# A change to a kernel

A Trainium2 kernel in Tile. Each change is traced through the code before it is run; then its result is given, and at the end why.

## The reference

~~~python
import math
import jax, jax.numpy as jnp
from jax import lax
import numpy as np
D_MODEL = 1024
BATCH = 1
SEQ = 1024
DEPTH = 1
DEC_BATCH = 1
DEC_SEQ = 1024
PAST_LEN = 128
D_MIX = D_MODEL
MLA_HEADS = 4
NOPE_DIM = 128
ROPE_DIM = 64
V_DIM = 128
QK_DIM = NOPE_DIM + ROPE_DIM
Q_LORA = 256
KV_LORA = 128
ROPE_THETA = 10000.0
Q_BLOCK = 128
MLA_WIDTH = MLA_HEADS * V_DIM
FOURIER_WIDTH = D_MIX - MLA_WIDTH
F_GROUPS = 8
F_GROUP_DIM = FOURIER_WIDTH // F_GROUPS
D_IN = Q_LORA + KV_LORA + ROPE_DIM + FOURIER_WIDTH
D_FF = int(math.ceil(8 * D_MODEL / 3 / 256) * 256)
N_MOD = 6
EPS = 1e-6
kernel_name = "hybrid_mla_fnet_adaln_encoder"
def rmsnorm(x, g):
    xf = x.astype(jnp.float32)
    y = xf * lax.rsqrt(jnp.mean(xf * xf, axis=-1, keepdims=True) + EPS)
    return (y * g.astype(jnp.float32)).astype(x.dtype)
def rope_tables(seq):
    pos = jnp.arange(seq, dtype=jnp.float32)
    inv = 1.0 / (ROPE_THETA ** (jnp.arange(0, ROPE_DIM, 2, dtype=jnp.float32) / ROPE_DIM))
    ang = pos[:, None] * inv[None, :]
    return jnp.cos(ang), jnp.sin(ang)
def apply_rope(x, cos, sin):
    half = ROPE_DIM // 2
    xf = x.astype(jnp.float32)
    x1, x2 = xf[..., :half], xf[..., half:]
    out = jnp.concatenate([x1 * cos - x2 * sin, x2 * cos + x1 * sin], axis=-1)
    return out.astype(x.dtype)
def mla_group(q_lat, kv_lat, k_pe, g_q_lat, w_uq, g_kv_lat, w_ukv):
    b, s, _ = q_lat.shape
    cos, sin = rope_tables(s)
    q = (rmsnorm(q_lat, g_q_lat) @ w_uq).reshape(b, s, MLA_HEADS, QK_DIM)
    q_nope, q_pe = q[..., :NOPE_DIM], q[..., NOPE_DIM:]
    q_pe = apply_rope(q_pe, cos[:, None, :], sin[:, None, :])
    kv = (rmsnorm(kv_lat, g_kv_lat) @ w_ukv).reshape(b, s, MLA_HEADS, NOPE_DIM + V_DIM)
    k_nope, v = kv[..., :NOPE_DIM], kv[..., NOPE_DIM:]
    k_pe = apply_rope(k_pe, cos, sin)
    scale = 1.0 / math.sqrt(QK_DIM)
    nb = s // Q_BLOCK
    qn = q_nope.reshape(b, nb, Q_BLOCK, MLA_HEADS, NOPE_DIM).transpose(1, 0, 2, 3, 4)
    qp = q_pe.reshape(b, nb, Q_BLOCK, MLA_HEADS, ROPE_DIM).transpose(1, 0, 2, 3, 4)
    def attend(args):
        qn_b, qp_b = args
        sc = (jnp.einsum('bqhd,bkhd->bhqk', qn_b, k_nope)
              + jnp.einsum('bqhr,bkr->bhqk', qp_b, k_pe)).astype(jnp.float32) * scale
        p = jax.nn.softmax(sc, axis=-1).astype(v.dtype)
        return jnp.einsum('bhqk,bkhd->bqhd', p, v)
    o = lax.map(attend, (qn, qp))
    return o.transpose(1, 0, 2, 3, 4).reshape(b, s, MLA_WIDTH)
def fourier_group(f_in, w_four):
    b, s, _ = f_in.shape
    f = f_in.reshape(b, s, F_GROUPS, F_GROUP_DIM).astype(jnp.float32)
    fr = jnp.real(jnp.fft.fft2(f, axes=(1, 3), norm='ortho')).astype(f_in.dtype)
    out = jnp.einsum('bsgc,gcd->bsgd', fr, w_four)
    return out.reshape(b, s, FOURIER_WIDTH)
def layer(x, c, w_ada, b_ada, g_mix, w_in, g_q_lat, w_uq, g_kv_lat, w_ukv, w_four,
          w_out, g_ffn, w_gate, w_up, w_down):
    mod = jax.nn.silu(c) @ w_ada + b_ada
    sh1, sc1, ga1, sh2, sc2, ga2 = [m[:, None, :] for m in jnp.split(mod, N_MOD, axis=-1)]
    h = rmsnorm(x, g_mix) * (1.0 + sc1) + sh1
    z = h @ w_in
    o1 = Q_LORA
    o2 = o1 + KV_LORA
    o3 = o2 + ROPE_DIM
    q_lat, kv_lat, k_pe, f_in = z[..., :o1], z[..., o1:o2], z[..., o2:o3], z[..., o3:]
    y_mla = mla_group(q_lat, kv_lat, k_pe, g_q_lat, w_uq, g_kv_lat, w_ukv)
    y_four = fourier_group(f_in, w_four)
    mix = jnp.concatenate([y_mla, y_four], axis=-1) @ w_out
    x = x + ga1 * mix
    h2 = rmsnorm(x, g_ffn) * (1.0 + sc2) + sh2
    ffn = (jax.nn.silu(h2 @ w_gate) * (h2 @ w_up)) @ w_down
    return x + ga2 * ffn
def setup_inputs(seed: int = 0) -> dict:
    key = jax.random.key(seed)
    ks = jax.random.split(key, 24)
    f32 = jnp.float32
    def nrm(k, shape, fan_in, mult=1.0):
        return jax.random.normal(k, shape, f32) * (mult * fan_in ** -0.5)
    def gain(k, shape):
        return 1.0 + 0.05 * jax.random.normal(k, shape, f32)
    return {
        "x_prompt": jax.random.normal(ks[0], (BATCH, SEQ, D_MODEL), f32),
        "x_sample": jax.random.normal(ks[1], (DEC_BATCH, DEC_SEQ, D_MODEL), f32),
        "c_prompt": jax.random.normal(ks[2], (BATCH, D_MODEL), f32),
        "c_sample": jax.random.normal(ks[3], (DEC_BATCH, D_MODEL), f32),
        "w_ada": nrm(ks[4], (DEPTH, D_MODEL, N_MOD * D_MODEL), D_MODEL, 0.5),
        "b_ada": 0.02 * jax.random.normal(ks[5], (DEPTH, N_MOD * D_MODEL), f32),
        "g_mix": gain(ks[6], (DEPTH, D_MODEL)),
        "w_in": nrm(ks[7], (DEPTH, D_MODEL, D_IN), D_MODEL),
        "g_q_lat": gain(ks[8], (DEPTH, Q_LORA)),
        "w_uq": nrm(ks[9], (DEPTH, Q_LORA, MLA_HEADS * QK_DIM), Q_LORA),
        "g_kv_lat": gain(ks[10], (DEPTH, KV_LORA)),
        "w_ukv": nrm(ks[11], (DEPTH, KV_LORA, MLA_HEADS * (NOPE_DIM + V_DIM)), KV_LORA),
        "w_four": nrm(ks[12], (DEPTH, F_GROUPS, F_GROUP_DIM, F_GROUP_DIM), F_GROUP_DIM),
        "w_out": nrm(ks[13], (DEPTH, D_MIX, D_MODEL), D_MIX),
        "g_ffn": gain(ks[14], (DEPTH, D_MODEL)),
        "w_gate": nrm(ks[15], (DEPTH, D_MODEL, D_FF), D_MODEL),
        "w_up": nrm(ks[16], (DEPTH, D_MODEL, D_FF), D_MODEL),
        "w_down": nrm(ks[17], (DEPTH, D_FF, D_MODEL), D_FF),
        "g_final": gain(ks[18], (D_MODEL,)),
    }
def reference(x_prompt, x_sample, c_prompt, c_sample, w_ada, b_ada, g_mix, w_in, g_q_lat,
              w_uq, g_kv_lat, w_ukv, w_four, w_out, g_ffn, w_gate, w_up, w_down, g_final):
    def trunk(x, c):
        for l in range(DEPTH):
            x = layer(x, c, w_ada[l], b_ada[l], g_mix[l], w_in[l], g_q_lat[l], w_uq[l],
                      g_kv_lat[l], w_ukv[l], w_four[l], w_out[l], g_ffn[l], w_gate[l],
                      w_up[l], w_down[l])
        return rmsnorm(x, g_final)
    y_prompt = trunk(x_prompt, c_prompt)
    y_sample = trunk(x_sample, c_sample)
    return (y_prompt, y_sample)
_drawn_inputs = setup_inputs
def setup_inputs(seed=0):
    import zlib
    import numpy as np
    out = dict(_drawn_inputs(seed))
    spreads = {}
    factors = {'b_ada': 2.799,
     'g_mix': 6.41,
     'g_q_lat': 8.0,
     'w_uq': 3.144,
     'g_kv_lat': 8.0,
     'g_ffn': 3.898}
    for name, (base, spread) in spreads.items():
        noise = np.random.default_rng([zlib.crc32(name.encode()), seed]).standard_normal(out[name].shape)
        drawn = base * np.exp(spread * noise) if base else spread * noise
        out[name] = __import__('jax').numpy.asarray(drawn.astype(out[name].dtype))
    for name, factor in factors.items():
        out[name] = (out[name] * factor).astype(out[name].dtype)
    return out
~~~

## The kernel

This version passes the check below. Parts that the changes do not touch are left out, as marked.

~~~python
import functools
import math
from contextlib import ExitStack
import numpy as np
import concourse.bass as bass
import concourse.tile as tile
from concourse import mybir
from concourse.masks import make_identity
from concourse._compat import with_exitstack
F32 = mybir.dt.float32
F32R = mybir.dt.float32r
BF16 = mybir.dt.bfloat16
# ... lines 13 to 17 left out
P = 128
D = 1024
N = 1024
NC = D // P
HEADS = 4
# ... lines 23 to 26 left out
KVL = 128
# ... lines 28 to 44 left out
NT = 514
NX = 2 * (NCOS + NNYQ)
@with_exitstack
def hybrid_encoder_kernel(ctx: ExitStack, tc: tile.TileContext, a: dict):
    nc = tc.nc
    here = {}
    def rd(t):
        return t.bitcast(F32)
    def split(hi, lo, src):
        here["a"] = nc.scalar.copy(hi, src).ins
        here["v"] = nc.vector.tensor_tensor(out=lo, in0=src, in1=rd(hi), op=ALU.subtract).ins
# ... lines 56 to 58 left out
    def behind():
        st = ExitStack()
        st.enter_context(tc.issue_after(here["a"]))
        st.enter_context(tc.issue_after(here["v"]))
        return st
# ... lines 64 to 67 left out
    const = ctx.enter_context(tc.tile_pool(name="const", bufs=1))
    tiny = ctx.enter_context(tc.tile_pool(name="tiny", bufs=4))
    dram = ctx.enter_context(tc.tile_pool(name="dram", bufs=1, space=DRAM))
    ident = const.tile([P, P], F32, name="ident")
    make_identity(nc, ident)
    identr = const.tile([P, P], F32R, name="identr")
    nc.vector.tensor_copy(identr, ident)
# ... lines 75 to 96 left out
    ga_d = dram.tile([P, 512], F32, name="ga_d")
# ... lines 98 to 103 left out
    lat_d = [[dram.tile([P, 4, N], F32, name=f"lat_d{s}{i}") for i in range(2)] for s in range(2)]
    ckv_d = [[dram.tile([P, 8, KVL], F32, name=f"ckv_d{s}{i}") for i in range(2)] for s in range(2)]
# ... lines 106 to 118 left out
    def mod_vecs(mr, bank, bT, gT, bcol, gi, sv, shv):
        pt = bank().rearrange("p (a b) -> p a b", a=4)
        for c in range(4):
            nc.tensor.transpose(pt[:, c, :], mr[:, c * P : (c + 1) * P], ident)
# ... lines 123 to 128 left out
    zpool = ExitStack()
# ... lines 130 to 135 left out
    with ExitStack() as st:
        p1b = st.enter_context(ExitStack())
        w2 = p1b.enter_context(tc.tile_pool(name="p1b", bufs=1, side="right", reuse_waits="tile"))
        w = st.enter_context(tc.tile_pool(name="p1", bufs=1, reuse_waits="tile"))
        pp = st.enter_context(tc.tile_pool(name="p1_ps", bufs=8, space=PSUM, reuse_waits="tile"))
        def bank():
            return pp.tile([P, 512], F32, tag="b", name="bank")
        def xtile():
            return w2.tile([P, D], F32, tag="x", name="xt", bufs=4)
        def stile(name):
            return w.tile([P, 512], F32, tag="sk", name=name, bufs=3)
        wuqT = w.tile([P, HEADS, QL], F32, tag="hh0", name="wuqT")
        wq = w2.tile([P, 4, 512], F32, tag="wada", name="wq", bufs=2).rearrange("p a b -> p (a b)")[:, :1536].rearrange("p (a b) -> p a b", a=2)
# ... lines 149 to 155 left out
        lw = w.tile([P, 4, P], F32, name="lw")
        zoc = [w.tile([P, NC, ZOW], F32R, name=f"zoc{i}") for i in range(2)]
        pk = w.tile([P, 2, KVL], F32, tag="kv", name="pk", bufs=2).rearrange("p a b -> p (a b)")[:, :211]
# ... lines 159 to 166 left out
        def wada_tile():
            return w2.tile([P, 4, 512], F32, tag="wada", name="wada", bufs=2)
# ... lines 169 to 175 left out
        def mod_mm(key, c, wt):
            if c == 0:
                mods[key] = bank()
            for n, j in enumerate((2, 3, 0, 1)):
                with tc.issue_after(here["m"]) if n else ExitStack():
                    here["m"] = nc.tensor.matmul(
                        mods[key][32 * j : 32 * j + 32, :], scT[:, c, :], wt[:, j, :], start=(c == 0), stop=(c == NC - 1)).ins
        def mod_row(key):
            mr = stile("modrow")
            nc.vector.tensor_copy(mr, mods.pop(key))
            return mr
# ... lines 187 to 193 left out
        def fold_q(wukT):
            for h in range(HEADS):
                ps = bank().rearrange("p (a b) -> p a b", a=4)
                for c in range(2):
                    nc.tensor.matmul(ps[:, c, :], wuqT[:, h, c * P : (c + 1) * P], wukT[:, h, :], start=True, stop=True)
                    nc.vector.scalar_tensor_tensor(
                        out=wq[:, c, h * P : (h + 1) * P], in0=ps[:, c, :], scalar=gq[:, c : c + 1], in1=gkvr,
# ... lines 201 to 205 left out
        def fold_out(h, wo2, wuvT, outs):
            for g in range(2):
                gs = slice(512 * g, 512 * g + 512)
                ps = bank()
                nc.tensor.matmul(ps, wuvT[:, h, :], wo2[:, h % 2, gs], start=True, stop=True)
                nc.vector.tensor_scalar(out=outs[g], in0=ps, scalar1=gq[:, 2:3], scalar2=None, op0=ALU.mult)
                folded.append((wo_d[:, h, gs], outs[g]))
# ... lines 213 to 216 left out
        def small_weights():
            w4 = w.tile([P, 4, 2, GD], F32, tag="gah0", name="w4")
            nc.sync.dma_start(w4, a["w4"])
            for b in range(2):
                pr = slice(64 * b, 64 * b + 64)
                for k, op in enumerate((ALU.add, ALU.subtract)):
                    nc.vector.tensor_tensor(out=lw[pr, :, 64 * k + 32 * b : 64 * k + 32 * b + 32], in0=w4[pr, :, 0, 0:32],
                                            in1=w4[pr, :, 1, 0:32], op=op)
                nc.vector.tensor_copy(lw[pr, :, 64 + 32 * b], w4[pr, :, 0, 32])
        def extras():
# ... lines 227 to 232 left out
            wo4 = []
            for c in range(NC):
                if c + 1 < NC:
                    nxt = mod_load(c + 1, cols1, wada_tile())
                else:
                    wo4.append(wo_load(2, wada_tile().rearrange("p a b -> p (a b)").rearrange("p (a b) -> p a b", a=2)))
                    bga = stile("bga")
                    nc.sync.dma_start(bga, a["bga"])
                mod_mm(1, c, wt)
                wt = nxt
# ... lines 243 to 251 stand in the diff
                gs = slice(512 * g, 512 * g + 512)
                ga = [w.tile([P, 512], F32, tag=f"gah{s}", name="gah") for s in range(2)]
                for s in range(2):
                    nc.sync.dma_start(ga[s], ga_d[32 * g + s, :].partition_broadcast(P))
                yield
                for c in range(4):
# ... lines 258 to 265 stand in the diff
                        nc.sync.dma_start(wm_d[s][:, c, gs], so)
                        if k == 1:
                            nc.sync.dma_start(
                                wn_d[NNYQ * s : NNYQ * s + NNYQ, gs].rearrange("(k r) n -> r k n", k=3)[4 * i : 4 * i + 4],
                                so[0:97:32, :].unsqueeze(1).broadcast_to([4, 3, 512]))
                    if c % 2 == 1:
                        yield
            yield
        def wz_load(i, t):
            t = t[:, : 4 * DZ].rearrange("p (a b) -> p a b", a=4)
# ... lines 276 to 280 left out
        def prep_wcs(i, wf):
            ps = bank().rearrange("p (a b) -> p a b", a=4)
            for p in range(4):
                nc.tensor.matmul(ps[:, p, :], wf[:, p, (i % 2) * P : (i % 2 + 1) * P], c2, start=True, stop=True)
            for v, sl in ((ps[:, :, 0:64], slice(0, NCOS)), (ps[:, :, 64:128], slice(NZC, NCS))):
# ... lines 286 to 288 left out
                nc.vector.tensor_tensor(out=l, in0=v, in1=rd(h), op=ALU.subtract)
            v = ps[:, :, 64:128:32].unsqueeze(1).broadcast_to([P, 3, 4, 2])
# ... lines 291 to 293 left out
            nc.vector.tensor_tensor(out=l, in0=v, in1=rd(h), op=ALU.subtract)
        pairs = [(s, j) for s in range(2) for j in range(4)]
        st1 = {}
        def x_load(k):
            s, j = pairs[k]
            st1["x", k] = [xtile() for _ in range(2)]
            for u in range(2):
                nc.sync.dma_start(st1["x", k][u], xs[s][rows(j, u), :])
        def xt_load(k):
            s, j = pairs[k]
            st1["hf", k] = w.tile([P, NC, 2, P], F32, tag=("hh0", "hl0")[k % 2], name="xT")
            nc.sync.dma_start(st1["hf", k], a[f"xt{s}"][j].rearrange("p (c u t) -> p c u t", c=NC, u=2))
        def norm(k):
            if ("x", k) not in st1:
                x_load(k)
            ms = tiny.tile([P, 2], F32, name="ms")
            xt = st1["x", k]
            for u in range(2):
                t = xt[u]
                jk = w.tile([P, D], BF16, tag="junk", name="junk", bufs=1)
                nc.scalar.activation(jk, t, AF.Square, scale=1.0 / 32.0, accum_out=ms[:, u : u + 1])
            r = rstd(ms, 2)
            if k > 1:
                st1["r", k] = r
                return
            for u in range(2):
                nc.vector.tensor_scalar(out=xt[u], in0=xt[u], scalar1=r[:, u : u + 1], scalar2=None, op0=ALU.mult)
        def scale_t(k):
            s, j = pairs[k]
            hf = st1["hf", k]
            r = st1.pop(("r", k))
            rr = bank()[:, : 2 * P]
            for u in range(2):
                nc.tensor.transpose(rr[:, u * P : u * P + P], r[:, u : u + 1].broadcast_to([P, P]), ident)
            for g in range(4):
                h = hf[:, 2 * g : 2 * g + 2].rearrange("p c u t -> p c (u t)")
# ... lines 330 to 333 left out
        def flip(k, g):
            s, j = pairs[k]
            if g == 0:
                st1["hf", k] = w2.tile([P, NC, 2, P], F32, tag="hf", name="hf", bufs=1)
                if k == 0:
                    st1["hh", k] = w.tile([P, NC, 2, P], F32R, tag="hh0", name="hh")
                    st1["hl", k] = w.tile([P, NC, 2, P], F32R, tag="hl0", name="hl")
            hf, xt = st1["hf", k], st1["x", k]
            pt = bank().rearrange("p (c u t) -> p c u t", c=2, u=2)
            for c in range(2):
                for u in range(2):
                    cc = 2 * g + c
                    nc.tensor.transpose(pt[:, c, u, :], xt[u][:, cc * P : (cc + 1) * P], ident)
            for c in range(2):
                cc = 2 * g + c
                if k == 0 and cc == 1:
                    nc.vector.tensor_scalar(out=hf[:, cc], in0=pt[:, c], scalar1=s1[s][:, cc : cc + 1],
                                            scalar2=sh1[s][:, cc : cc + 1], op0=ALU.mult, op1=ALU.add)
                    continue
                nc.scalar.activation(hf[:, cc], pt[:, c], AF.Identity, bias=sh1[s][:, cc : cc + 1], scale=s1[s][:, cc : cc + 1])
            if k == 0:
                gs = slice(2 * g, 2 * g + 2)
                split(st1["hh", k][:, gs], st1["hl", k][:, gs], hf[:, gs])
        def evenodd(k, root=None):
            hf = st1.pop(("hf", k))
            eo = []
            if k % 2 == 1:
                both = [w.tile([P, 2, NC, P], F32R, tag=f"h{t}1", name=f"eo{t}") for t in "hl"]
            for i, op in enumerate((ALU.add, ALU.subtract)):
                f = w.tile([P, NC, P], F32, tag="eo", name="eo", bufs=1)
                if k % 2 == 1:
                    fh, fl = both[0][:, i], both[1][:, i]
                else:
                    fh = w.tile([P, NC, P], F32R, tag=f"eoh{i}", name="eoh", bufs=1)
                    fl = w.tile([P, NC, P], F32R, tag=f"eol{i}", name="eol", bufs=1)
                for g in range(2):
                    gs = slice(4 * g, 4 * g + 4)
                    with tc.issue_after(root) if root is not None and i == 1 else ExitStack():
                        nc.gpsimd.tensor_tensor(out=f[:, gs], in0=hf[:, gs, 0, :], in1=hf[:, gs, 1, :], op=op)
                    split(fh[:, gs], fl[:, gs], f[:, gs])
                eo.append((fh, fl))
            st1["eo", k] = eo
        def zproj(k, u):
            hh, hl_ = st1["hh", k], st1["hl", k]
            pz = bank()
            for c in range(NC):
                mm3(pz[:, :DZ], hh[:, c, u, :], hl_[:, c, u, :], wz_h[:, c, :], wz_l[:, c, :], c == 0, c == NC - 1)
            z_out(k, u, pz, stile("lat"))
        def zboth(k, between):
            eo = st1["eo", k]
            pz = [bank() for _ in range(2)]
            for i in range(2):
                for c in range(NC):
                    mm3(pz[i][:, :DZ], eo[i][0][:, c, :], eo[i][1][:, c, :], wz_h[:, c, :], wz_l[:, c, :], c == 0, c == NC - 1)
                if i == 0:
                    between()
# ... lines 390 to 397 stand in the diff
                                               op0=ALU.mult, op1=ALU.add)
            for u in range(2):
                z_out(k, u, sk[u], sk[u])
        def z_out(k, u, pz, sk):
            s, j = pairs[k]
            ti = 4 * u + j
            jk = w.tile([P, D], BF16, tag="junk", name="junk", bufs=1)
            mz = tiny.tile([P, 2], F32, name="mz")
            nc.scalar.activation(jk[:, :QL], pz[:, :QL], AF.Square, scale=1.0 / 16.0, accum_out=mz[:, 0:1])
            here["sq"] = nc.scalar.activation(jk[:, QL : QL + KVL], pz[:, QL : QL + KVL], AF.Square,
                                              scale=1.0 / math.sqrt(KVL), accum_out=mz[:, 1:2]).ins
            rz = rstd(mz, 2)
            kp = pz[:, QL + KVL : DZ]
            t1 = w.tile([P, 2 * ROPE], F32, tag="t1", name="t1", bufs=2)
            nc.vector.tensor_tensor(out=t1[:, :64], in0=kp, in1=ropec[:, ti, :], op=ALU.mult)
            nc.vector.tensor_tensor(out=t1[:, 64:96], in0=kp[:, 32:], in1=ropes[:, ti, :32], op=ALU.mult)
            nc.vector.tensor_tensor(out=t1[:, 96:], in0=kp[:, :32], in1=ropes[:, ti, 32:], op=ALU.mult)
            for d in range(2):
                nc.gpsimd.tensor_tensor(out=sk[:, 384 + 64 * d : 448 + 64 * d], in0=t1[:, :64], in1=t1[:, 64:], op=ALU.add)
            nc.vector.tensor_scalar(out=sk[:, :QL], in0=pz[:, :QL], scalar1=rz[:, 0:1], scalar2=None, op0=ALU.mult)
            nc.vector.tensor_scalar(out=sk[:, QL : QL + KVL], in0=pz[:, QL : QL + KVL], scalar1=rz[:, 1:2],
                                    scalar2=None, op0=ALU.mult)
# ... lines 420 to 439 stand in the diff
            n0, n1 = ((0, NZC), (NZC, NCS))[i]
            pc = bank()
            for c in range(NC):
                mm3(pc[:, : n1 - n0], eo[i][0][:, c, :], eo[i][1][:, c, :], wcs_h[:, c, n0:n1], wcs_l[:, c, n0:n1],
                    c == 0, c == NC - 1)
            z = (zc, zs)[i][s]
            if j % 2 == 0:
                nc.scalar.copy(z[:, j, :], pc[:, : n1 - n0])
            else:
# ... lines 449 to 459 left out
            if i == 1 and j == 0:
                for k in range(2):
                    nc.vector.tensor_copy(zoc[k][:, :, 2 * s : 2 * s + 2], rd(eo[1][k][:, :, 0:2]))
# ... lines 463 to 469 left out
        def wide(tag, shape=(P, 4, 512)):
            return (w2 if tag == "hf" else w).tile(list(shape), F32, tag=tag, name="wide")
# ... lines 472 to 475 left out
        nc.gpsimd.memset(lw, 0.0)
        wuvT = w.tile([P, HEADS, KVL], F32, tag="gah1", name="wuvT")
        nc.sync.dma_start(wuvT, a["wuvT"])
        wo2 = [wo_load(0, wide("hf", (P, 2, D)))]
# ... lines 480 to 486 left out
        def wf_load(q):
            wf.append(w.tile([P, 4, 256], F32, tag=("eoh0", "eol0", "eoh1", "eol1")[q], name="wf", bufs=1))
# ... lines 489 to 494 left out
        wo2.append(wo_load(1, wide("hl1", (P, 2, D))))
        wt.append(mod_load(3, cols0, wada_tile()))
# ... lines 497 to 507 left out
        norm(0)
        wz0 = wz_load(0, wide("hf", (P, 4 * 512)))
# ... lines 510 to 513 left out
        with tc.issue_after(here["m"]):
# ... lines 515 to 523 left out
        for dst, so in folded[4:]:
            nc.sync.dma_start(dst, so)
        nc.sync.dma_start(wq_d, wq)
        for dst, so in folded[:4]:
            nc.sync.dma_start(dst, so)
# ... lines 529 to 533 left out
        mr = w.tile([P, 4, 256], F32, tag="eol1", name="modrow", bufs=1).rearrange("p a b -> p (a b)")[:, :512]
        nc.vector.tensor_copy(mr, mods.pop(0))
        mod_vecs(mr, bank, bT, gT, 0, 0, s1, sh1)
# ... lines 537 to 540 left out
        flip(0, 2)
        flip(0, 3)
        x_load(2)
        with behind():
            norm(1)
        norm1 = here["p"]
        more = extras()
        next(more)
        zproj(0, 0)
        evenodd(0, norm1)
# ... lines 551 to 559 stand in the diff
                flip(1, 1)
            next(more, None)
            latents(0, 0)
            flip(1, 2)
            flip(1, 3)
            next(more, None)
            latents(0, 1)
            next(more, None)
# ... lines 568 to 574 stand in the diff
                if k + 1 < nk:
                    here["l0"] = here["a"], here["v"]
                latents(k, 1)
        def pair(k):
            if k == 0:
                return first_pair()
            if k + 2 < nk:
                xt_load(k + 2)
            if k + 3 < nk:
                x_load(k + 3)
            def prepare():
                scale_t(k + 1)
                if 2 < k + 2 < nk:
                    norm(k + 2)
# ... lines 589 to 601 stand in the diff
            fourier_in(k, 1)
            if k + 1 == nk:
                late_latents(k)
        for k in range(nk - 1):
            pair(k)
        assert next(more, 1) == 1
        p1b.close()
        P2 = ExitStack()
        wr = P2.enter_context(tc.tile_pool(name="praw", bufs=1, side="right", reuse_waits="tile"))
        tb = [[None] * 2, [None] * 2]
        def raw_tile(name):
            return wr.tile([P, NT], F32, tag="raw", name=name, bufs=8)
        raws = {}
        for k, n in enumerate((NT, 512)):
            for c in range(2):
                raws[k, c] = raw_tile("raw")
                nc.sync.dma_start(raws[k, c][:, :n], a["tcos" if k == 0 else "tsin"][:, c, :])
        tb[0] = [wr.tile([P, 2, NT], F32R, name=f"tb0{i}") for i in range(2)]
        tcor = wr.tile([P, NTE], F32R, name="tcor")
# ... lines 621 to 623 left out
        zxs = [wr.tile([P, NX], F32R, name=f"zx{i}") for i in range(2)]
        split(zxs[0], zxs[1], zx)
        def zcos_split(s):
            z = [wr.tile([P, 4, NCOS], F32R, tag=f"z{i}", name=f"zh{i}", bufs=1) for i in range(2)]
# ... lines 628 to 630 left out
        z0 = zcos_split(0)
        def wm_half(s, g, h, pool):
            wm = [pool.tile([P, 2, 512], F32R, tag=f"wm{i}{g}{h}", name=f"wm{i}{g}{h}", bufs=1) for i in range(2)]
            for c in range(2):
                raw = raw_tile("wraw")[:, :512]
                here["wraw"] = nc.sync.dma_start(raw, wm_d[s][:, 2 * h + c, 512 * g : 512 * g + 512]).ins
                if h == 0:
                    split(wm[0][:, c, :], wm[1][:, c, :], raw)
                else:
                    nc.scalar.activation(wm[0][:, c, :], raw, AF.Copy, scale=cmask[:, 6:7])
# ... lines 641 to 648 stand in the diff
    S = {}
    def add_x(i):
        s, b, g = i // 8, i // 2 % 4, i % 2
        bs = slice(256 * b, 256 * b + 256)
        gs = slice(512 * g, 512 * g + 512)
        pc = tiny.tile([P, 1], F32, name="pc")
        place = nc.gpsimd.tensor_tensor(out=pc, in0=S["rr"], in1=S["rr"], op=ALU.add).ins
        with tc.issue_after(place):
            nc.gpsimd.dma_start(fo_d[s][bs, gs], xs[s][bs, gs], accum_op=ALU.add)
    def half(name):
        return e.tile([P, 512], F32, tag="hv", name=name, bufs=2)
    def load_seq(s, lp=None):
        lat = [(e if s == 0 else lp).tile([P, 2, N], F32R, tag=f"lat{s}{i}", name=f"lat{s}{i}") for i in range(2)]
        ckv = [e.tile([P, 8, KVL], F32R, tag=f"ckv{i}", name=f"ckv{i}", bufs=1) for i in range(2)]
        for i in range(2):
            nc.sync.dma_start(rd(lat[i]), lat_d[s][i][:, 2:4, :])
        for i in range(2):
            nc.sync.dma_start(rd(ckv[i]), ckv_d[s][i])
        S[s] = (lat, ckv)
    def load_q(s, b):
        ql = [e.tile([P, 2, 256], F32R, tag=f"ql{i}", name=f"ql{i}", bufs=2) for i in range(2)]
        for i in range(2):
            nc.sync.dma_start(rd(ql[i]), lat_d[s][i][:, 0:2, 256 * b : 256 * b + 256])
        S["q", s, b] = ql
    def rope_q(s, b, u, bankf):
        ql = S["q", s, b]
        ti = 2 * b + u
# ... lines 676 to 681 left out
        cb = rc[:, ti : ti + 1, :].broadcast_to([P, HEADS, ROPE])
        sb = rs[:, ti : ti + 1, :].broadcast_to([P, HEADS, ROPE])
# ... lines 684 to 687 left out
        sk = e.tile([P, HEADS, P], F32R, tag="sk", name="qsk", bufs=2)
        nc.scalar.copy(sk[:, :, :64], t1[:, 0])
        nc.vector.tensor_tensor(out=sk[:, :, 64:], in0=t1[:, 0], in1=rd(sk[:, :, :64]), op=ALU.subtract)
        S["sk", s, b, u] = sk
    def rope_flip(s, b, u, bankf):
        sk = S.pop(("sk", s, b, u))
        pt = bankf("pqt", F32R)
        for h in range(HEADS):
            nc.tensor.transpose(pt[:, h, :], sk[:, h, :], identr)
        qp = e.tile([P, HEADS, P], F32R, tag="qp", name="qp", bufs=4)
        nc.scalar.copy(qp, rd(pt))
# ... lines 699 to 708 left out
    def stage3_loads():
        for tag, n, bufs in (("qp", 512, 4), ("hv", 512, 2), ("sk", 512, 2), ("gah", 512, 1), ("qa0", 256, 3), ("qa1", 256, 3),
                             ("ckv0", 1024, 1), ("ckv1", 1024, 1), ("ql0", 512, 2), ("ql1", 512, 2), ("rc", 512, 1), ("rs", 512, 1)):
            e.tile([P, n], F32, tag=tag, name=tag, bufs=bufs)
        lat = [e.tile([P, 2, N], F32R, tag=f"lat0{i}", name=f"lat0{i}") for i in range(2)]
# ... lines 714 to 717 left out
        S[0], S["q", 0, 0] = (lat, ckv), ql
        for i in range(2):
            last = nc.sync.dma_start(rd(ql[i]), lat_d[0][i][:, 0:2, 0:256]).ins
        def then(out, in_):
            nonlocal last
            with tc.issue_after(last):
# ... lines 724 to 727 left out
        S["ld2"] = [(rd(lat[i]), lat_d[0][i][:, 2:4, :]) for i in range(2)] + [(rd(ckv[i]), ckv_d[0][i]) for i in range(2)]
        return rc, rs
    E0 = ExitStack()
# ... lines 731 to 733 left out
    with ExitStack() as st:
        early = st.enter_context(ExitStack())
        wa = early.enter_context(tc.tile_pool(name="p2a", bufs=1, reuse_waits="tile"))
        w = st.enter_context(tc.tile_pool(name="p2", bufs=1, side="right", reuse_waits="tile"))
        pp = st.enter_context(tc.tile_pool(name="p2_ps", bufs=8, space=PSUM, reuse_waits="tile"))
# ... lines 739 to 750 left out
        def zsplit(s, zcos=None):
# ... lines 752 to 754 left out
            with behind() if s == 0 else ExitStack():
# ... lines 756 to 758 left out
        def dft(s):
            z = zh.pop(s)
            A = [w.tile([P, 2, NT], F32R, tag=f"A{i}", name=f"A{i}", bufs=1) for i in range(2)]
            B = [w.tile([P, 2, 512], F32R, tag=f"B{i}", name=f"B{i}", bufs=1) for i in range(2)]
            for q in (0, 2, 1) if s == 0 else (0, 1):
# ... lines 764 to 782 left out
                if q == 2:
                    nc.vector.tensor_scalar(out=al, in0=al, scalar1=cmask[:m, 1:2], scalar2=None, op0=ALU.mult)
                    nc.vector.scalar_tensor_tensor(out=nyt[:m], in0=rd(ah), scalar=cmask[:m, 0:1], in1=al,
# ... lines 786 to 796 left out
        def prep_wm(s):
            wms[s] = {}
            for g in range(2):
                gs = slice(512 * g, 512 * g + 512)
# ... lines 801 to 804 left out
                nc.sync.dma_start(wnr[:NY2], wn_d[:, gs])
                halves = [wm0 if (s, g, h) == (0, 0, 0) else wm_half(s, g, h, wr if (g, h) == (0, 0) else w) for h in range(2)]
                nc.scalar.copy(wnh, wnr)
                nc.gpsimd.tensor_tensor(out=wnr, in0=wnr, in1=rd(wnh), op=ALU.subtract)
                nc.gpsimd.tensor_scalar(out=wnr, in0=wnr, scalar1=cmask[:, 3 + 2 * s : 4 + 2 * s], scalar2=None, op0=ALU.mult)
                nc.vector.scalar_tensor_tensor(out=wn, in0=rd(wnh), scalar=cmask[:, 2 + 2 * s : 3 + 2 * s], in1=wnr,
                                               op0=ALU.mult, op1=ALU.add)
                wms[s][g] = halves, wn
        def fourier_out(s, ABn, j, g):
# ... lines 814 to 816 left out
            gs = slice(512 * g, 512 * g + 512)
# ... lines 818 to 834 left out
            for u in range(2):
                here["st"] = nc.sync.dma_start(fo_d[s][rows(j, u), gs], ed[u]).ins
        nyq_split()
        zsplit(0, z0)
        nc.sync.dma_start(rd(wq_l), wq_d)
# ... lines 840 to 846 left out
        with tc.issue_after(mk[0]), tc.issue_after(mk[1]):
            prep_wm(0)
        with tc.issue_after(last_b[0]), tc.issue_after(last_b[1]):
# ... lines 850 to 857 left out
        def mod2(c):
            if c + 3 < NC and c >= 0:
                mod2_load(c + 3)
            if c >= 0:
                if c == 0:
                    chunks["ps"] = bank2()
                wt = chunks.pop(c)
                for j in range(4):
                    nc.tensor.matmul(chunks["ps"][32 * j : 32 * j + 32, :], scT[:, c, :], wt[:, j, :],
# ... lines 867 to 870 left out
        with tc.issue_after(here["wraw"]):
            for c in range(3):
                mod2_load(c)
        for s in range(2):
            for t in range(8):
                with tc.issue_after(S["ld"]) if s == 1 and t < 2 else ExitStack():
                    fourier_out(s, abn, (1, 2, 3, 0)[t % 4], t // 4)
                if s == 1 and t < 4:
                    with tc.issue_after(here["st"]):
                        nc.sync.dma_start(*S["ld2"].pop(0))
                if s == 1 and t == 3:
# ... lines 882 to 884 left out
                    with tc.issue_after(here["a"]):
                        nc.scalar.activation(ex, ex, AF.Exp)
                    with tc.issue_after(here["ed"]):
                        for u in range(2):
                            rope_q(0, 0, u, bank2)
                if s == 1 and t == 5:
                    with tc.issue_after(here["ed"]):
# ... lines 892 to 894 left out
                if s == 0:
                    mod2(t)
                    if t in (4, 6):
                        c = t // 2 - 2
                        with behind():
                            split(wq_h[:, c, :], wq_l[:, c, :], rd(wq_l[:, c, :]))
            if s == 0:
                mr = wa.tile([P, 512], F32, name="modrow2")
                nc.vector.tensor_copy(mr, chunks.pop("ps"))
                abn = dft(1)
                prep_wm(1)
                mod_vecs(mr, bank2, bT, gT, 24, 1, s2, sh2)
                early.close()
                E3 = ExitStack()
# ... lines 909 to 912 left out
    tail = ExitStack()
# ... lines 914 to 925 left out
    def out_proj(s, b, u, g):
        o, x2 = S["o", s, b], S["x2", s, b, u]
        us = slice(u * P, u * P + P)
        gs = slice(512 * g, 512 * g + 512)
        pm = gbank()
        for h in range(HEADS):
            mm3(pm, o[0][:, h, us], o[1][:, h, us], wv[0][:, h, gs], wv[1][:, h, gs], h == 0, h == HEADS - 1)
        here["v"] = nc.vector.tensor_tensor(out=x2[:, gs], in0=x2[:, gs], in1=pm, op=ALU.add).ins
    def norm2(s, b, u, pool):
        r0 = (2 * b + u) * P
        x2 = S.pop(("x2", s, b, u))
# ... lines 937 to 939 left out
        sq = nc.scalar.activation(xn, x2, AF.Square, scale=1.0 / 32.0, accum_out=ms[:, 0:1]).ins
        r = rstd(ms[:, 0:1], 1)
        here["n"] = sq, nc.vector.tensor_scalar(out=xn, in0=x2, scalar1=r[:, 0:1], scalar2=None, op0=ALU.mult).ins
        S["xn", s, b, u] = xn
    def flip_h(s, b, u):
        r0 = (2 * b + u) * P
        xn = S.pop(("xn", s, b, u))
        for g in range(2):
            ht = tl.tile([P, 4, P], F32, tag="ht", name="ht", bufs=2)
            pt = tbank("pht")
            for c in range(4):
                nc.tensor.transpose(pt[:, c, :], xn[:, (4 * g + c) * P : (4 * g + c + 1) * P], ident)
# ... lines 952 to 966 left out
    with ExitStack() as st:
        w = st.enter_context(tc.tile_pool(name="p3", bufs=1, side="right", reuse_waits="tile"))
        pp = st.enter_context(tc.tile_pool(name="p3_ps", bufs=1, space=PSUM, reuse_waits="tile"))
        st.enter_context(E0)
        st.enter_context(E3)
        def scores(s, b, h, u):
            lat = S[s][0]
            qa, qp = S["qa", s, b, h], S["qp", s, b, u]
            us = slice(u * P, u * P + P)
            ps = pp.tile([P, N], F32, tag="s", name="ps_s", bufs=2)
            for g in range(2):
                gs = slice(512 * g, 512 * g + 512)
                o = ps[:, gs]
                nc.tensor.matmul(o, qa[0][:, us], lat[0][:, 0, gs], start=True, stop=False)
                nc.tensor.matmul(o, qa[0][:, us], lat[1][:, 0, gs], start=False, stop=False)
                nc.tensor.matmul(o, qa[1][:, us], lat[0][:, 0, gs], start=False, stop=False)
                nc.tensor.matmul(o, qp[:, h, :], lat[0][:, 1, gs], start=False, stop=False)
                nc.tensor.matmul(o, qp[:, h, :], lat[1][:, 1, gs], start=False, stop=True)
# ... lines 985 to 988 left out
            nc.vector.tensor_reduce(out=mx, in_=ps, axis=AX.X, op=ALU.max)
            ins = nc.vector.tensor_scalar(out=nb, in0=mx, scalar1=-SCALE, scalar2=None, op0=ALU.mult).ins
            if "late" in S:
                first(ins, S.pop("late"))
            p = w.tile([P, N], F32, tag="p", name="p", bufs=3)
            nc.scalar.activation(p, ps, AF.Exp, bias=nb, scale=SCALE, accum_out=sm)
# ... lines 995 to 998 left out
        def flip_p(s, b, h, u):
            p = S.pop(("p", s, b, h, u))
# ... lines 1001 to 1003 left out
            for g in range(2):
                pt = tbank("ppt")
                for c in range(4):
                    nc.tensor.transpose(pt[:, c, :], p[:, (4 * g + c) * P : (4 * g + c + 1) * P], ident)
                split(pth[:, 4 * g : 4 * g + 4, u, :], ptl[:, 4 * g : 4 * g + 4, u, :], pt)
        def values(s, b, h):
            ckv = S[s][1]
            pth, ptl = S.pop(("pt", s, b, h))
# ... lines 1012 to 1020 left out
        def gate_half(s, g):
            S["ga"] = e.tile([P, 512], F32, tag="gah", name="gah")
            nc.sync.dma_start(S["ga"], ga_d[32 * g + s, :].partition_broadcast(P))
        def comb_h(s, c):
# ... lines 1025 to 1029 left out
            with tc.issue_after(here["p"]):
# ... lines 1031 to 1035 left out
        def wv_load(s, g):
            gs = slice(512 * g, 512 * g + 512)
            raw4 = (w if s == 0 else e).tile([P, 4, 512], F32, tag=f"lat{1 - s}{g}", name="wvr4")
            for h in range(HEADS):
                raw = raw4[:, h, :]
                nc.sync.dma_start(raw, wo_d[:, h, gs])
# ... lines 1042 to 1044 left out
        def wv_gate(i):
            h, g = i % 4, i // 4
            with tc.issue_after(here["p"]):
                nc.gpsimd.tensor_tensor(out=S["wv", h, g], in0=S["wv", h, g], in1=S["ga"], op=ALU.mult)
        def wv_split(i):
            h, g = i % 4, i // 4
            gs = slice(512 * g, 512 * g + 512)
            with behind():
                split(wv[0][:, h, gs], wv[1][:, h, gs], S.pop(("wv", h, g)))
        todo = {k: [] for k in range(nit)}
        for g in range(2):
            if g == 0:
                todo[0].append(lambda: gate_half(0, 0))
            todo[0].append(lambda g=g: wv_load(0, g))
            todo[34 + g].append(lambda g=g: gate_half(1, g))
            todo[34 + g].append(lambda g=g: wv_load(1, g))
        for i in range(8):
            todo[39 + i // 2].append(lambda i=i: wv_split(i))
            todo[(4, 4, 5, 5, 6, 6, 7, 7)[i]].append(lambda i=i: wv_gate(i))
            if i == 3:
                todo[5].append(lambda: gate_half(0, 1))
            todo[6 + i // 2].append(lambda i=i: wv_split(i))
        for c, k in enumerate((49, 51, 57, 59)):
            todo[k].append(lambda c=c: comb_h(0, c))
        for i, k in enumerate((6, 8, 10, 12, 17, 18, 19, 25, 26, 27, 33, 34, 35, 41, 42, 43)):
            todo[k].append(lambda i=i: add_x(i))
        for u in range(2):
            todo[60 + u].append(lambda u=u: out_load(1, 2, u))
# ... lines 1073 to 1111 left out
    with ExitStack() as st:
        w = st.enter_context(tc.tile_pool(name="p5", bufs=1, reuse_waits="tile"))
# ... lines 1114 to 1120 left out
        def prep_h(H, s, n):
# ... lines 1122 to 1146 left out
            for i, k in enumerate(HK):
                H[k] = [quad(f"H{k}{j}", F32R) for j in range(2)]
                for c in range(0, 4, n):
# ... lines 1150 to 1154 left out
                    if c + n == 4:
                        raw.pop(k)
# ... lines 1157 to 1175 left out
        def norm3(u, jk=None):
            x2 = S.pop(("x2", 1, 3, u))
# ... lines 1178 to 1184 left out
        def flip2(b, xn, bankf, hts):
            for g in range(4):
                pt = bankf().rearrange("p (c u t) -> p c u t", c=2, u=2)
                for c in range(2):
                    for u in range(2):
                        nc.tensor.transpose(pt[:, c, u, :], xn[u][:, (2 * g + c) * P : (2 * g + c + 1) * P], ident)
# ... lines 1191 to 1199 left out
        next(prep)
        r, wc = S.pop("rgu"), quad("H41")
        after_a, after_v = S.pop("tail")
        with tc.issue_after(after_a), tc.issue_after(after_v):
            next(prep)
            next(prep)
            first(here["a"], S.pop(("tail", 5)))
            first(here["v"], S.pop(("tail", 6)))
            first(here["v"], S.pop(("tail", 2)))
            first(here["v"], S["tail", 4])
            first(here["a"], S.pop(("tail", 7)))
        with tc.issue_after(S.pop(("tail", 4))):
            w0 = sums_w([r[:, 0, :512], r[:, 0, 512:], r[:, 1, :512], r[:, 1, 512:]], lambda i: wc[:, i, :], nc.vector)
            first(here["s"], S["tail", 3])
            with tc.issue_after(S.pop(("tail", 3))):
                next(prep)
                next(prep)
# ... lines 1217 to 1219 left out
        def prep_step(n):
            with tc.issue_after(here["v"]):
                for _ in range(n):
                    next(prep, None)
        for n in range(4):
# ... lines 1225 to 1228 left out
            if n == 1:
                hts = quad("H40")
                flip2(2, [S.pop(("xn", 1, 2, u)) for u in range(2)], lambda: tbank("pht").rearrange("p a b -> p (a b)"),
# ... lines 1232 to 1235 left out
        w5 = st.enter_context(tc.tile_pool(name="p5b", bufs=1, side="right", reuse_waits="tile"))
        pp = st.enter_context(tc.tile_pool(name="p5_ps", bufs=8, space=PSUM, reuse_waits="tile"))
# ... lines 1238 to 1252 left out
        for s in range(2):
# ... lines 1254 to 1295 left out
            def prod(ps, k, wt, first):
                wh, wl = wt
                for c in range(4):
                    cs = slice(c * P, c * P + P)
                    mm3(ps, wh[:, cs], wl[:, cs], H[k][0][:, c, :], H[k][1][:, c, :], first and c == 0, c == 3, not first)
# ... lines 1301 to 1318 left out
            if s == 0:
                wts = [hl(w0[i]) for i in range(4)]
                with behind():
                    for _ in range(2):
                        next(prep)
# ... lines 1324 to 1327 left out
            for n, f in enumerate(order):
# ... lines 1329 to 1337 left out
                def step(j, ps, k, first, src=src):
                    prod(ps, k, cur[j], first)
                    if s == 0 and n == 0:
                        if j == 0:
                            cur.extend(hl(v) for v in w0[4:])
                            w0.clear()
                            S["n3"] = norm3(1, S.pop("jk3").bitcast(BF16))
                        if j < 3:
                            with behind():
                                for _ in range(2):
                                    next(prep, None)
                            if j == 1:
                                with behind():
                                    S.pop("n3")()
# ... lines 1352 to 1355 left out
                        for i in ((), (), (), (0, 1), (2, 3), (4,), (5, 6))[j]:
                            nxt.append(hl(src[i]))
                        if j == 6:
                            flip2(3, [S.pop(("xn", 1, 3, u)) for u in range(2)], bank, lambda g: val())
                    elif s == 1 and n == 0:
                        if j == 2:
                            with tc.issue_after(here["u2"]):
                                S["w1"] = sums_w(src, lambda i: val(), nc.vector)
                        with behind(), tc.issue_after(here["c"]) if j > 1 else ExitStack():
                            for i in ((), (), (0,), (1, 2), (3,), (4,), (5, 6))[j]:
                                nxt.append(hl(S["w1"][i]))
                        if j == 6:
                            S.pop("w1")
                    elif src is not None:
                        nxt.append(hl(src[j]))
                    if s == 0 and n == 1 and j == 2:
                        S.pop("w1", None)
                def pend():
                    if pending:
                        with behind():
                            pending.pop(0)()
# ... lines 1377 to 1412 left out
            for j in range(2):
                nc.sync.dma_start(ga[:, 512 * j : 512 * j + 512], ga_d[64 + 32 * j + s, :].partition_broadcast(P))
            Hn = {} if s == 0 else None
            held = []
            def prep_last():
# ... lines 1418 to 1424 left out
                for f, tag in enumerate(tags):
# ... lines 1426 to 1433 left out
                    raw.pop(f)
                    held.append(q)
# ... lines 1436 to 1439 left out
            def put_next(f):
                next(prep1, None)
# ... lines 1442 to 1446 left out
            def prod2(ps, k, first, last, hook=None):
                for f in range(NF // 2):
# ... lines 1449 to 1455 left out
                    for t in range(4):
                        tt = slice(t * P, t * P + P)
                        mm3(ps[t], ah[:, tt], al[:, tt], bh, bl, first and f == 0, last and f == NF // 2 - 1, not first)
                    if hook is not None:
                        hook(f)
            def resid(v, t, g, ps):
                gs = slice(512 * g[1], 512 * g[1] + 512)
                r0 = 512 * g[0] + P * t
                xr = val()
                nc.sync.dma_start(xr, x2_d[s][r0 : r0 + P, gs])
                nc.vector.tensor_tensor(out=v, in0=(v if ps is None else ps), in1=ga[:, gs], op=ALU.mult)
# ... lines 1467 to 1474 left out
            def last_part(half, t, v, g, ps, z, m=m, me=me, ga=ga):
                nc.vector.tensor_tensor(out=z, in0=ps, in1=ga[:, 512 * g : 512 * g + 512], op=ALU.mult)
# ... lines 1477 to 1479 left out
            def rows_out(v0, v1, half, g, ps, s=s, last_part=last_part):
# ... lines 1481 to 1490 left out
                def at(i):
# ... lines 1492 to 1495 left out
                    if i < 4:
                        rr[i] = last_part(half, i, (v0, v1)[g][i], g, ps[i], val())
                        ps[i] = None
# ... lines 1499 to 1614 left out
def _layout(i):
    slots = _slots()
    sq = {k: np.asarray(v)[0] for k, v in i.items() if k != "g_final"}
# ... lines 1618 to 1664 left out
~~~

## The check

Each version is built for the chip and then run in the instruction-level simulator with its race detector on. The run must end, and the outputs must be finite and agree with the reference within bounds. A version can fail by a data race, a semaphore race, a deadlock, NaN or inf, wrong values, a read of memory that it has not written, or a refusal by the build. The simulator fills memory that was never written with NaN and refuses most reads of bytes that still belong to an earlier tile. Tile gives a tile its slot at its first write; tiles of one tag take their slots in the order in which the code first writes them, while other ready work may be reordered; a deadlock over slots is found when the kernel is built.

## Change 1, to the kernel above

~~~diff
--- before.py
+++ after.py
@@ -243,9 +243,9 @@
                 yield
             mr = mod_row(1)
             add(mr, mr, bga, nc.vector)
-            nc.sync.dma_start(ga_d, mr)
             wo4.append(wo_load(3, wada_tile().rearrange("p a b -> p (a b)").rearrange("p (a b) -> p a b", a=2)))
             yield
+            nc.sync.dma_start(ga_d, mr)
             yield
             yield
             for g in range(2):
@@ -258,8 +258,9 @@
                     k, i = c // 2, c % 2
                     ps = bank()
                     for q in range(2):
-                        nc.tensor.matmul(ps[64 * q : 64 * q + 64, :], lw[:, 2 * i + q, 64 * k : 64 * k + 64], wo4[i][:, q, gs],
-                                         start=True, stop=True)
+                        with tc.issue_after(here["t"]):
+                            nc.tensor.matmul(ps[64 * q : 64 * q + 64, :], lw[:, 2 * i + q, 64 * k : 64 * k + 64], wo4[i][:, q, gs],
+                                             start=True, stop=True)
                     for s in range(2):
                         so = stile("so")
                         nc.vector.tensor_tensor(out=so, in0=ps, in1=ga[s], op=ALU.mult)
@@ -390,8 +391,9 @@
             if k < 2 or k == nk - 1:
                 sk = [stile("lat") for _ in range(2)]
             else:
-                both = w2.tile([P, 2, 512], F32, tag="hf", name="lat2", bufs=1)
-                sk = [both[:, u, :] for u in range(2)]
+                if k == 2:
+                    st1["lat"] = w2.tile([P, 4, 512], F32, tag="hf", name="lat4", bufs=1)
+                sk = [st1["lat"][:, 2 * (k % 2) + u, :] for u in range(2)]
             nc.scalar.activation(sk[1][:, :DZ], pz[0][:, :DZ], AF.Copy, scale=0.5)
             for u in range(2):
                 nc.vector.scalar_tensor_tensor(out=sk[u][:, :DZ], in0=pz[1][:, :DZ], scalar=(0.5, -0.5)[u], in1=sk[1][:, :DZ],
@@ -420,20 +422,28 @@
             kv = w.tile([P, 2, KVL], F32R, tag="kv", name="kv", bufs=2)
             split(kv[:, 0, :], kv[:, 1, :], sk[:, QL : QL + KVL])
             for i in range(2):
-                nc.sync.dma_start(ckv_d[s][i][:, ti, :], rd(kv[:, i, :]))
+                st1.setdefault("st", []).append((ckv_d[s][i][:, ti, :], rd(kv[:, i, :])))
             st1["sk", k, u] = sk
+            if k == 0:
+                flush()
+        def flush():
+            for dst, t in st1.pop("st", ()):
+                nc.sync.dma_start(dst, t)
         def latents(k, u):
             s, j = pairs[k]
             ti = 4 * u + j
             sk = st1.pop(("sk", k, u))
             pl = bank()
-            for c in range(4):
-                nc.tensor.transpose(pl[:, c * P : (c + 1) * P], sk[:, c * P : (c + 1) * P], ident)
+            with tc.issue_after(here["t"]) if k > 0 else ExitStack():
+                for c in range(4):
+                    nc.tensor.transpose(pl[:, c * P : (c + 1) * P], sk[:, c * P : (c + 1) * P], ident)
             lh = w.tile([P, 512], F32R, tag="lh", name="lh", bufs=2)
             ll = w.tile([P, 512], F32R, tag="ll", name="ll", bufs=2)
             split(lh, ll, pl)
             for i, t in enumerate((lh, ll)):
-                nc.sync.dma_start(lat_d[s][i][:, :, ti * P : ti * P + P], rd(t).rearrange("p (a b) -> p a b", a=4))
+                st1.setdefault("st", []).append((lat_d[s][i][:, :, ti * P : ti * P + P], rd(t).rearrange("p (a b) -> p a b", a=4)))
+            if k == 0:
+                flush()
         def fourier_in(k, i):
             s, j = pairs[k]
             eo = st1["eo", k]
@@ -551,9 +561,6 @@
         nk = len(pairs)
         def first_pair():
             zproj(0, 1)
-            with tc.issue_after(here["sq"]), tc.issue_after(here["p"]):
-                norm(2)
-            root2 = here["p"]
             fourier_in(0, 0)
             with tc.issue_after(here["t"]):
                 flip(1, 0)
@@ -568,7 +575,8 @@
             xt_load(2)
             x_load(3)
             fourier_in(0, 1)
-            evenodd(1, root2)
+            evenodd(1)
+            norm(2)
         def late_latents(k):
             if k > 0:
                 latents(k, 0)
@@ -589,13 +597,17 @@
                 evenodd(k + 1)
             if 2 < k < nk - 1:
                 prepare()
-            next(more, None)
+            if k > 2:
+                next(more, None)
             def between():
+                flush()
                 if k < 3:
                     prepare()
-                late_latents(k - 1)
                 next(more, None)
             zboth(k, between)
+            late_latents(k - 1)
+            if k + 1 == nk:
+                st1["wm0"] = wm_half(0, 0, 0, wr)
             next(more, None)
             fourier_in(k, 0)
             next(more, None)
@@ -641,8 +653,8 @@
                     nc.vector.scalar_tensor_tensor(out=wm[1][:, c, :], in0=raw, scalar=cmask[:, 6:7],
                                                    in1=rd(wm[0][:, c, :]), op0=ALU.mult, op1=ALU.subtract)
             return wm
-        wm0 = wm_half(0, 0, 0, wr)
         pair(nk - 1)
+        wm0 = st1.pop("wm0")
         with tc.issue_after(here["l0"][0]), tc.issue_after(here["l0"][1]):
             for c in range(2):
                 split(tb[0][0][:, c, :], tb[0][1][:, c, :], raws[0, c])
~~~

### Trace

1. The hunks, in order.
 - extras: the store `nc.sync.dma_start(ga_d, mr)` moves past one `yield`.
 - extras: the w4 matmuls gain an order edge on `here["t"]`.
 - zboth: `lat2` (one [P,2,512] tile per k) becomes one [P,4,512] tile `lat4`, tag `hf`, made at k = 2.
 - z_out and latents: the stores to `ckv_d` and `lat_d` go to the list `st1["st"]`, and a new `flush()` issues them. The transposes gain an edge for k > 0.
 - first_pair: `norm(2)` moves behind `evenodd(1)`, and `root2` is gone.
 - pair: one `next(more)` is dropped for k ≤ 2. `between` gains `flush()`. `late_latents(k - 1)` moves behind `zboth`. `wm_half(0,0,0,wr)` moves into pair 7.
 - After pair 7, `wm0` is popped from `st1`.

2. Is `ga_d` still written before it is read? The store sits after the first `yield` that follows `mr`. Two more yields follow it, then `nc.sync.dma_start(ga[s], ga_d[32 * g + s, :]...)`. Program order holds, and `ga_d` is a tile, so the dependency is tracked. `mr` keeps its `sk` slot over one more yield. On the printed yields this is pair 2, whose `zboth` takes no `stile`. Closed.

3. Does `assert next(more, 1) == 1` still hold? The printed yields are 8 (c = 0..7), 3, 2 × 3 and a last one, 18 in all. Lines 227 to 232 are left out. Calls now: 1 before first_pair, 3 in it, 3 each in pairs 1 and 2, 4 each in pairs 3 to 6, so 1 + 3 + 6 + 16 = 26, against 28 before. Twenty-six covers the 18 printed yields and leaves room for eight more. No printed line breaks the assertion.

4. Can the `sk` tag (3 slots) lock up now that `latents(1, u)` comes later? From k = 0 to `modrow`, the tiles in write order: two of k = 0, two of k = 1, then `bga`, then `modrow`. With the printed yields, `bga` is taken at c = 7 in `between` of pair 2. Its slot was that of lat(0,1), which `latents(0, 1)` frees in pair 0. `modrow` comes at the next call, after `late_latents(1)`. That wait points only at earlier code. Closed.

5. Is `lat4` big enough and safe to rewrite? [P,4,512] F32 is 8192 bytes per partition, and `hf` at [P,8,2,128] F32 is also 8192, so the slot does not grow. k = 2 writes rows 0 and 1, k = 3 rows 2 and 3, k = 4 rows 0 and 1 again. `late_latents(2)` reads rows 0 and 1 in pair 3, before pair 4 writes them. Pair 7 takes the `stile` branch because `k == nk - 1`, and `latents(6)` reads rows 0 and 1, which pair 6 wrote. Closed.

6. `p1b.close()` precedes pair 7, and `latents(6, u)` in pair 7 reads a tile of `w2`. Does a tile of `praw` over those bytes form a cycle? The old code had the same shape of read inside `between`, but the read now comes after `zboth(7)`, so the chain is longer. `raws`, `tb` and `zx` may wait for those transposes. The operands printed for `zboth(7)` are `eo`, `wz_h`, `wz_l` and `w` tiles, none of them in `wr`. `wm_half`, which takes `raw` slots and both split engines, now follows `late_latents(6)`. No printed edge returns from the `wr` tiles to the transposes. The line that sets `here["t"]` is left out, but its value was taken earlier in the code than each new edge. No cycle is found.

7. `norm(2)` at the end of first_pair: `st1["x", 2]` comes from `x_load(2)`, and `st1["r", 2]` is popped by `scale_t(2)` in pair 1's `prepare()`. Producer precedes consumer. `evenodd(1)` uses the default `root=None`. Closed.

8. Do the deferred stores keep `kv`, `lh` and `ll` (bufs = 2 each) within their slots? Pair k adds two `kv` tiles in `z_out(k, 0..1)` and two `lh` and two `ll` in `latents(k - 1, 0..1)`. The next pair's `between` flushes before its own `z_out` and `latents`. So at most two per tag are pending when a flush comes. For k = 0 both functions flush at once. In pair 1 `st1.pop("st", ())` finds nothing, and the loop is empty. Slots close.

9. Does each entry of the list meet a flush? `flush()` is a new name, and its only calls are in the hunks: `if k == 0: flush()` twice, and the first line of `between`.
 - Pair 1: `between` flushes nothing, `z_out(1)` adds 4 entries, and `late_latents(0)` does nothing under `if k > 0`.
 - Pair 2: flushes those 4, then adds 4 from `z_out(2)` and 4 from `latents(1)`.
 - Middle, pair 5: flushes `z_out(4)` and `latents(3)`, adds `z_out(5)` and `latents(4)`.
 - Pair 6: adds `z_out(6)` and `latents(5)`.
 - Pair 7: `zboth` calls `between()` only at `i == 0`, and that call flushes `z_out(6)` and `latents(5)`. Afterwards `z_out(7)` adds 4, `late_latents(6)` adds 4, and `late_latents(7)` after `fourier_in(7, 1)` adds 4.
 After pair 7 comes `wm0 = st1.pop("wm0")`, then the `tb` splits. No flush is there. Twelve stores are never issued.

10. Which bytes do they cover? `pairs[6]` is (1, 2) and `pairs[7]` is (1, 3), with `ti = 4 * u + j`. The missing `lat_d[1][i][:, :, ti*P : ti*P+P]` are ti = 2, 6, 3 and 7, that is columns 256..511 and 768..1023 for both i. The missing `ckv_d[1][i][:, ti, :]` are ti = 3 and 7. The old code stored each directly inside `z_out` and `latents`, so the removed `dma_start` lines were those writers.

11. Who reads them? `load_seq` for s = 1 does `nc.sync.dma_start(rd(lat[i]), lat_d[s][i][:, 2:4, :])` over all 1024 columns, and `nc.sync.dma_start(rd(ckv[i]), ckv_d[s][i])` over all 8 blocks. `load_q(1, b)` reads columns 256b..256b+255, so b = 1 and b = 3 are entirely unwritten. Half of the keys of sequence 1 come from DRAM that nothing wrote. Both DRAM tiles are partly written, so a producer for the tile exists and nothing printed stops the build. The loads meet NaN fill.

12. The extras matmuls under `issue_after(here["t"])` still write [64q, 64q+64) of one bank with start and stop both set. Only their order changes. Closed.

13. Weighing: the twelve lost stores are certain on every schedule and are first met when sequence 1's latents are loaded. Nothing earlier was found that stops the build or races. The fault is a read of DRAM that was never written. It would show as NaN if the read itself were let through, so the nearest alternative is E. The forecast is a failure by the unwritten read.

Verdict before the run: it reads memory that it has not written, or goes out of bounds (chance of passing: 4 in 100).

### Result

The version produced NaN or inf.

~~~text
NonfiniteError: lat_d10_92 has 131072 nan elements, 50%
~~~

## Trying a fix

Steps 9 to 11 found it: `lat_d10` is `lat_d[1][0]`. Its `2:4` load covers 128 × 2 × 1024 elements; four of eight blocks are missing, hence 131072, 50%. Pair 7 needs two flushes, because `late_latents(7)` reuses the two `lh` and `ll` slots.

~~~diff
--- before.py
+++ after.py
@@ -608,4 +608,5 @@
             late_latents(k - 1)
             if k + 1 == nk:
+                flush()
                 st1["wm0"] = wm_half(0, 0, 0, wr)
             next(more, None)
@@ -615,4 +616,5 @@
             if k + 1 == nk:
                 late_latents(k)
+                flush()
         for k in range(nk - 1):
             pair(k)
~~~

The first flush issues eight stores, from `z_out(7)` and `latents(6)`; the second issues the four from `latents(7)`. At most two tiles per tag are pending, so no slot is reused before its store. The eight stores of the first flush precede the `wm_half` loads in the code and depend on nothing from them. No space is added. The stopped run may hide a later race or wrong value in left-out lines, a modest risk. Chance of passing: 88 in 100.

The patched version passed the check.

The run confirms that the twelve stores now reach DRAM before sequence 1's loads; the patched version was not run on a chip. The patch cures the fault and keeps the deferral, only placing eight stores ahead of the `wm_half` loads. "Pair 7 needs two flushes" is too strong: one flush after the last `late_latents(k)` would issue all twelve, since a slot's release waits for every access to its tile, and the printed stores from `latents(6)` need nothing from `latents(7)`.

## Why change 1 failed

A queued store exists only once `nc.sync.dma_start` is called, so the last append needs a `flush()` behind it. That rule comes from the code; the NaN comes from the simulator's fill. Before the change, `z_out` and `latents` called `dma_start` themselves, so no round could lose a store. A chip would be harmed: the latents would be missing from DRAM and the loads would take whatever bytes lie there.

The trace in hindsight. The cause was reached by step 9, and steps 10 and 11 give the right columns.

Only the form was misjudged. Step 13 expects "a failure by the unwritten read"; the read was reported as a `NonfiniteError` on the data, the form the same step named as nearest alternative. The recounts of yields (18), calls (26 against 28) and `lat4` bytes (8192) hold. Step 8 is too general: pair 7 runs both `late_latents(6)` and `late_latents(7)`, so the change queues four `lh` and four `ll` tiles there, not two of each. That did not cause this failure, and the patched version flushes between the two calls.

The patched version passed with the yields, the `sk` slots and the `praw` chain as the change left them, which settles the doubts of steps 3, 4 and 6. Those steps rested partly on left-out lines.

To carry over. When a change turns direct stores into a list emptied by a flush at the start of the next round, run the last round by hand and check that a flush follows its final append.
